# A change to a kernel

A Trainium2 kernel in raw Bass. Each change is traced through the code before it is run; then its result is given, and at the end why.

## The inputs

From the reference program:

~~~python
D_MODEL = 2048
BATCH = 1
SEQ = 256
DEPTH = 1
D_INNER_A = 3 * D_MODEL // 2
HEAD_DIM_A = 64
N_HEADS_A = D_INNER_A // HEAD_DIM_A
N_GROUPS_A = 8
HEADS_PER_GROUP = N_HEADS_A // N_GROUPS_A
D_STATE_A = 128
CONV_A = 4
CHUNK = 256
CONV_DIM_A = D_INNER_A + 2 * N_GROUPS_A * D_STATE_A
D_S5 = D_MODEL // 2
S5_GROUP = 16
N_GROUPS_S5 = D_S5 // S5_GROUP
S5_STATE = 64
D_FF = 256 * ((8 * D_MODEL // 3 + 255) // 256)
CONV_FFN = 3
EPS = 1e-6
DT_MIN = 1e-3
DT_MAX = 1e-1
EIG_MAX = -1e-4
IN_COLS = D_INNER_A + CONV_DIM_A + N_HEADS_A + D_S5 + 2 * D_MODEL
kernel_name = "hybrid_ssd_s5_gated_convffn"
~~~

The reference program's inputs, by name, type and shape:

~~~text
x: float32 [1, 256, 2048]
norm_mix_w: float32 [1, 2048]
w_in: float32 [1, 2048, 13360]
conv_a_w: float32 [1, 4, 5120]
conv_a_b: float32 [1, 5120]
dt_bias: float32 [1, 48]
a_log: float32 [1, 48]
d_a: float32 [1, 48]
norm_a_w: float32 [1, 3072]
w_proj_a: float32 [1, 3072, 2048]
s5_lam_re: float32 [1, 64, 64]
s5_lam_im: float32 [1, 64, 64]
s5_log_dt: float32 [1, 64]
s5_b_re: float32 [1, 64, 64, 16]
s5_b_im: float32 [1, 64, 64, 16]
s5_c_re: float32 [1, 64, 16, 64]
s5_c_im: float32 [1, 64, 16, 64]
s5_d: float32 [1, 1024]
w_s5_glu: float32 [1, 1024, 4096]
w_out: float32 [1, 2048, 2048]
norm_ffn_w: float32 [1, 2048]
w_up: float32 [1, 2048, 11264]
conv_ffn_w: float32 [1, 3, 11264]
conv_ffn_b: float32 [1, 11264]
w_down: float32 [1, 5632, 2048]
norm_final_w: float32 [2048]
~~~

## The kernel

This version passes the check below. Parts that the changes do not touch are left out, as marked.

~~~python
import math
from contextlib import ExitStack
import numpy as np
import concourse.bass as bass
from concourse import mybir
F32, F32R, I32 = mybir.dt.float32, mybir.dt.float32r, mybir.dt.int32
ALU, ACTF = mybir.AluOpType, mybir.ActivationFunctionType
ds = bass.ds
P = 128
L = 256
D_MODEL, D_INNER, D_S5, D_FF = 2048, 3072, 1024, 5632
HEADS, GROUPS = 48, 8
# ... lines 13 to 16 left out
KT = D_MODEL // P
S5T = 32
RING = 4
# ... lines 20 to 23 left out
UNIT0, GROUP0, N_UNITS, N_ALL = {}, {}, 0, 0
for _n, (_g, _q, _b) in PHASES.items():
    UNIT0[_n], GROUP0[_n] = N_UNITS, N_ALL
    N_UNITS, N_ALL = N_UNITS + _g * _q, N_ALL + _g
# ... lines 28 to 36 left out
TWO_PI = 6.2831850
class Tally:
    def __init__(self, eng, sem):
        self.eng, self.sem, self.n, self.i, self.per, self.start = eng, sem, 0, None, 0, 0
    def enter(self, i, per, first=0):
        self.i, self.per, self.first, self.start = i, per, first, self.n
    def leave(self, turns):
        assert self.n - self.start == self.per, f"{self.n - self.start} steps in a turn, not {self.per}"
        self.i, self.n = None, self.start + (turns - self.first) * self.per
# ... lines 46 to 51 left out
    def done(self, ins):
        self.begun(ins)
        self.hold()
def build_program(nc, a, out):
    ctx = ExitStack()
    with ctx:
        base = nc.sbuf_base + -nc.sbuf_base % 64
        room = nc.sbuf_usable_end - base
        K = 1024
# ... lines 61 to 67 left out
        act16 = at("act16", [P, KT, 2 * L], F32R, 48 * K)
        zx = at("zx", [P, 24, 2, L], F32, 80 * K)
# ... lines 70 to 73 left out
        gates = at("gates", [P, 32, L], F32, 128 * K)
        bc = at("bc", [P, GROUPS, 2, L], F32, 152 * K)
        xin = at("xin", [P, KT, L], F32, 152 * K)
        ub = at("ub", [P, 8, L], F32, 168 * K)
        h = at("h", [P, KT, L], F32, 168 * K)
        yb_hl = at("yb_hl", [P, 8, 2 * L], F32R, 181 * K)
# ... lines 80 to 92 left out
        s5p = at("s5p", [P, 21, S5T], F32, 120 * K)
# ... lines 94 to 96 left out
        W = 176 * K
# ... lines 98 to 104 left out
        dtt = at("dtt", [P, 2, HEADS], F32, W + 20480)
        dtw = at("dtw", [P, 7, L], F32, W)
        C = W + 21 * K
        hw = at("hw", [P, 2, L], F32, 189 * K)
        hsum = at("hsum", [P, 2, L], F32, C)
        tsum = at("tsum", [P, 2, L], F32, C + 2048)
# ... lines 111 to 114 left out
        rs = at("rs", [P, L], F32, C + 8832)
# ... lines 116 to 118 left out
        s5k = at("s5k", [P, 2, S5T], F32, C + 10368)
        dtp = at("dtp", [P, 3], F32, C + 10624)
        scr = nc.dram_tensor("decay_rows", (HEADS, L), F32).ap()
        psum = ctx.enter_context(nc.psum_tensor("psum", [P, 8, 512], F32))
# ... lines 123 to 127 left out
        DTT = psum[:, 5, 0:2 * HEADS].rearrange("p (s h) -> p s h", s=2)
# ... lines 129 to 133 left out
        hi_ready, lo_ready, unit_used, hsum_ready, sum_ready = map(
            sem, ("hi_ready", "lo_ready", "unit_used", "hsum_ready", "sum_ready"))
        dve_step, act_step, pool_step, const_ready = map(sem, ("dve_step", "act_step", "pool_step", "const_ready"))
        s5_square, s5_inv, dtp_in = sem("s5_square"), sem("s5_inv"), sem("dtp_in")
        xsq_used, xw_ready, xwhi_ready, xwlo_ready, u_ready, s5p_ready, hw_ready, hwhi_ready, hwlo_ready = map(
            sem, ("xsq_used", "xw_ready", "xwhi_ready", "xwlo_ready", "u_ready", "s5p_ready", "hw_ready", "hwhi_ready",
                  "hwlo_ready"))
        xsq_ready, sq_ready, sqacc_ready, ns_ready, rs_ready, v_ready, vhi_ready, vlo_ready = map(
            sem, ("xsq_ready", "sq_ready", "sqacc_ready", "ns_ready", "rs_ready", "v_ready", "vhi_ready", "vlo_ready"))
        dt_in, dt_exp, dt_row, dt_T, dt_v = map(sem, ("dt_in", "dt_exp", "dt_row", "dt_T", "dt_v"))
        iota_ready, angm_ready, tap_ready = map(sem, ("iota_ready", "angm_ready", "tap_ready"))
        th_ready, sincos, bu_ready, ang_ready, tab_ready, x5_ready, y5_ready, cz_ready, y5_out, y5_gelu, y5_hi, y5_lo = map(
            sem, ("th_ready", "sincos", "bu_ready", "ang_ready", "tab_ready", "x5_ready", "y5_ready", "cz_ready",
                  "y5_out", "y5_gelu", "y5_hi", "y5_lo"))
# ... lines 148 to 150 left out
        yz_ready, ysq_ready, yns_ready, yrs_ready, yv_ready, yhi_ready, ylo_ready = map(
            sem, ("yz_ready", "ysq_ready", "yns_ready", "yrs_ready", "yv_ready", "yhi_ready", "ylo_ready"))
        ga_sig, gb_sig, glu_sig, m_sum, m_hi, m_lo, conv2_done, silu2_done, f_sum, f_hi, f_lo = map(
            sem, ("ga_sig", "gb_sig", "glu_sig", "m_sum", "m_hi", "m_lo", "conv2_done", "silu2_done", "f_sum",
                  "f_hi", "f_lo"))
# ... lines 156 to 162 left out
        def _(sp):
# ... lines 164 to 186 left out
        def _(pool):
# ... lines 188 to 219 left out
            def horner(to, x, coefs):
                step.done(G.tensor_scalar(to, x, coefs[0], None, ALU.mult))
                for c in coefs[1:]:
                    both(to, to, c, x, ALU.add, ALU.mult)
            def mul(to, x, y, op=ALU.mult):
                step.done(G.tensor_tensor(to, x, y, op))
# ... lines 226 to 294 left out
            for n in range(2):
# ... lines 296 to 298 left out
                with pool.Fori(0, 8) as i:
                    pool.wait_ge(sqacc_ready, i + (9 * n + 1))
                    pool.wait_ge(sq_ready, i + (8 * n + 1))
                    nc.gpsimd.tensor_tensor(sqacc[:, :, :], sqacc[:, :, :], sq[:, :, :],
                                            ALU.add).then_inc(sqacc_ready, 1)
        @block.scalar
        def _(act):
            step = Tally(act, act_step)
            fn = nc.scalar.activation
            def split_hi(n, ahead=0):
                s = n % RING
                act.wait_ge(w_in[s], ahead * (16 // RING) + 16 * (n // RING + 1))
                if n >= RING:
                    act.wait_ge(unit_used, ahead + (n - RING + 1))
                fn(whi[:, s, :], raw[:, s, :], ACTF.Copy).then_inc(hi_ready, 1)
            def take_hsum(g, end, gi=0, ui=0):
                act.wait_ge(unit_used, ui + end)
                if g:
                    act.wait_ge(sum_ready, gi + g)
                tiles = slice(0, 2 if g else 1)
                fn(hsum[:, tiles, :], sums(g, 1)[:, tiles, :], ACTF.Copy).then_inc(hsum_ready, 1)
            def root(count, to):
                step.done(fn(rs[:, :], NS, ACTF.Ln, bias=EPS, scale=1.0 / count))
                fn(rs[:, :], rs[:, :], ACTF.Exp, scale=-0.5).then_inc(to, 1)
            def phase(name):
                groups, quads, per = PHASES[name]
                return groups // per, per, quads, UNIT0[name], GROUP0[name]
            def squares(c):
# ... lines 327 to 329 left out
                fn(xsq[:, c % 2], xin[:, 4 * c:4 * c + 4, :], ACTF.Square).then_inc(xsq_ready, 1)
            def weighed_hi(c):
                act.wait_ge(xw_ready, c + 1)
                fn(nw[:, 4 * c:4 * c + 4, 0:L], xin[:, 4 * c:4 * c + 4, :], ACTF.Copy).then_inc(xwhi_ready, 1)
# ... lines 334 to 338 left out
            squares(3)
            weighed_hi(2)
            split_hi(0)
# ... lines 342 to 370 stand in the diff
                step.done(fn(ang[:, 1, :], iota[:, :], ACTF.Identity, scale=f, bias=0.25))
                fn(angm[:, :, :], ang[:, :, :], ACTF.Identity, bias=MAGIC).then_inc(angm_ready, 1)
# ... lines 373 to 384 stand in the diff
                for t in range(2):
                    if name == "zx":
                        to, q = zx[:, ds(i * 4 + (r - 1 + t), 1), 1, :], i * 4 + (r - 1 + t)
                    else:
                        to, q = bc[:, ds(i * 4 + r, 1), t, :], i * 8 + (24 + 2 * r + t)
                    ins = fn(to.rearrange("p o n -> p (o n)"), cpad[:, t, 3:3 + L], ACTF.Identity,
                             scale=col("conv_a_w", q * 4 + 3), bias=col("conv_a_b", q))
# ... lines 392 to 397 stand in the diff
                    fn(to, to, ACTF.Silu).then_inc(z_done, 1)
                elif name == "zx":
                    act.wait_ge(conv_done, i * 2 + (r // 2 + 1))
                    act.nop(nofuse=True)
                    to = zx[:, ds(i * 4 + (r - 1), 2), 1, :]
                    fn(to, to, ACTF.Silu).then_inc(xbc_done, 1)
                else:
                    act.wait_ge(conv_done, i * per + (12 + r + 1))
                    to = bc[:, ds(i * 4 + r, 1), :, :].rearrange("p o c n -> p (o c) n")
# ... lines 407 to 439 stand in the diff
                step.leave(6)
            mixer_turn("bc", 0, 6, ("zx", 5, 3))
            mixer_turn("bc", 1, 7, ("bc", 0, 3))
            def group_root(g):
                act.wait_ge(yns_ready, g + 1)
                root(TPG * P, yrs_ready)
            def group_hi(g):
                act.wait_ge(yv_ready, g + 1)
                fn(y_hl[:, ds(g * TPG, TPG), 0:L], zx[:, ds(g * TPG, TPG), 1, :], ACTF.Copy).then_inc(yhi_ready, 1)
            def gate_turn(i, prev):
                _, per, quads, u0, g0 = phase("gate")
                def hi(j):
                    split_hi(u0 + j + RING, i * 8)
                def decay(half):
                    act.wait_ge(scan_ready, i * 2 + (half + 1))
                    fn(dec[half][:, :, :], dec[half][:, :, :], ACTF.Exp).then_inc(exp_ready, 1)
# ... lines 456 to 460 left out
                fn(bst[:, :], bc[:, ds(i, 1), 0, :].rearrange("p o n -> p (o n)"), ACTF.Copy).then_inc(staged, 1)
                fn(xst[:, :, :], zx[:, ds(i * TPG, TPG), 1, :], ACTF.Copy).then_inc(staged, 1)
# ... lines 463 to 484 left out
                fn(zx[:, ds(i * TPG, TPG), 0, :], zx[:, ds(i * TPG, TPG), 1, :], ACTF.Square).then_inc(ysq_ready, 1)
                take_hsum(g0 + 1, u0 + 8, i * 2, i * 8)
            gate_turn(0, None)
            with act.Fori(1, GROUPS) as i:
# ... lines 489 to 510 stand in the diff
            def merged_hi(g):
                act.wait_ge(m_sum, g + 1)
                fn(act16[:, ds(g, 1), 0:L], gates[:, ds(g, 1), :], ACTF.Copy).then_inc(m_hi, 1)
            def glu_turn(i, r, prev):
                _, per, quads, u0, g0 = phase("glu")
                to = gates[:, ds(i * 2 + (16 + r), 1), :]
                fn(to, to, ACTF.Sigmoid).then_inc(gb_sig, 1)
# ... lines 518 to 531 left out
            def weighed_h_hi(g):
                act.wait_ge(hw_ready, g + 1)
                act.nop(nofuse=True)
                fn(nw[:, ds(g * 2, 2), 0:L], hw[:, :, :], ACTF.Copy).then_inc(hwhi_ready, 1)
            def residual_phase(name, n, i, r, prev=None, last=False):
# ... lines 537 to 544 left out
                act.wait_ge(sum_ready, i * per + (g0 + r + 1))
                act.wait_ge(sqacc_ready, i * per + (9 * n + r + 1))
                fn(sq[:, :, :], h[:, ds(i * (2 * per) + 2 * r, 2), :], ACTF.Square).then_inc(sq_ready, 1)
# ... lines 548 to 559 left out
            def up_turn(i, r, prev, skip=0):
                _, per, quads, u0, g0 = phase("up")
# ... lines 562 to 589 left out
        def _(dve):
            step = Tally(dve, dve_step)
            V = nc.vector
            def split_lo(n, ahead=0):
                s = n % RING
                dve.wait_ge(hi_ready, ahead + (n + 1))
                V.tensor_tensor(wlo[:, s, :], raw[:, s, :], whi[:, s, :], ALU.subtract).then_inc(lo_ready, 1)
            def add_halves(to, g, gi=0):
                dve.wait_ge(hsum_ready, gi + (g + 1))
                tiles = slice(0, 2 if g else 1)
                V.tensor_tensor(to, sums(g, 0)[:, tiles, :], hsum[:, tiles, :], ALU.add).then_inc(sum_ready, 1)
            def wide_rs(n):
                return rs[:, :].rearrange("p (o n) -> p o n", o=1).to_broadcast([P, n, L])
            def horner(to, x, coefs):
                step.done(V.tensor_scalar(to, x, coefs[0], None, ALU.mult))
                for c in coefs[1:]:
                    step.done(V.scalar_tensor_tensor(to, to, c, x, ALU.add, ALU.mult))
            def mul(to, x, y, op=ALU.mult):
                step.done(V.tensor_tensor(to, x, y, op))
# ... lines 609 to 613 left out
            def weighed_lo(c):
                dve.wait_ge(xwhi_ready, c + 1)
                k = slice(4 * c, 4 * c + 4)
                V.tensor_tensor(nw[:, k, L:2 * L], xin[:, k, :], nw[:, k, 0:L], ALU.subtract).then_inc(xwlo_ready, 1)
# ... lines 618 to 625 left out
            split_lo(0)
            weighed_lo(3)
            for n in range(1, RING):
                split_lo(n)
# ... lines 630 to 677 stand in the diff
                V.scalar_tensor_tensor(ang[:, :, :], angm[:, :, :], MAGIC, ang[:, :, :], ALU.subtract,
                                       ALU.subtract).then_inc(ang_ready, 1)
            def s5_turn_back(r, count, first):
                if not first:
                    dve.wait_ge(x5_ready, count - 1)
                dve.wait_ge(tab_ready, count)
                dve.wait_ge(bu_ready, count)
                step.begun(V.tensor_tensor(rot1[:, :, :], BU[r % 2], cos2[r % 2], ALU.mult))
                step.begun(V.tensor_tensor(rot2[:, :, :], BU[r % 2], sin2[r % 2], ALU.mult))
            def s5_inputs(r, count, first):
                step.hold()
                if not (first and r < 2):
                    dve.wait_ge(y5_ready, count - 2)
                step.begun(V.tensor_tensor(st[r % 2][:, 0, :], rot1[:, 0, :], rot2[:, 1, :], ALU.add))
                step.begun(V.tensor_tensor(st[r % 2][:, 1, :], rot1[:, 1, :], rot2[:, 0, :], ALU.subtract))
# ... lines 693 to 701 left out
            def s5_states(r):
                step.hold()
                V.tensor_tensor(st[r % 2][:, 0, :], rot2[:, 0, :], rot3[:, 1, :], ALU.subtract)
                V.tensor_tensor(st[r % 2][:, 1, :], rot2[:, 1, :], rot3[:, 0, :], ALU.add).then_inc(x5_ready, 1)
            def conv_pair(to, tile, taps, w, b, ready, tap_done=False):
                for k in range(taps - (2 if tap_done else 1), -1, -1):
                    off = 3 - (taps - 1) + k
                    for t in range(2):
# ... lines 710 to 712 left out
                        else:
                            if not (tap_done and k == taps - 2):
                                step.hold(but=1)
                            ins = V.scalar_tensor_tensor(to[t], src, col(w, q * taps + k), to[t], ALU.mult, ALU.add)
                        if k or not t:
                            step.begun(ins)
                ins.then_inc(ready, 1)
            def s5_out(blk):
                dve.wait_ge(y5_ready, blk * 4 + 4)
                to = ub[:, ds(blk, 1), :].rearrange("p o n -> p (o n)")
# ... lines 723 to 735 stand in the diff
                else:
                    dve.wait_ge(tap_ready, i * per + (12 + r + 1))
                if name == "zx":
                    to = [zx[:, ds(i * 4 + (r - 1 + t), 1), 1, :].rearrange("p o n -> p (o n)") for t in range(2)]
                    conv_pair(to, i * 4 + (r - 1), 4, "conv_a_w", "conv_a_b", conv_done, True)
                else:
                    to = [bc[:, ds(i * 4 + r, 1), t, :].rearrange("p o n -> p (o n)") for t in range(2)]
                    conv_pair(to, i * 8 + (24 + 2 * r), 4, "conv_a_w", "conv_a_b", conv_done, True)
# ... lines 744 to 753 stand in the diff
                    before = (name, i, r - 1) if r else prev
# ... lines 755 to 773 stand in the diff
                            ins = V.tensor_copy(cz[rows, :, :, 16 * g:16 * g + 16],
                                                cfold[rows, :, ds(blk * 4, 4), :].rearrange("p c r n -> p r c n"))
                        ins.then_inc(cz_ready, 1)
                    s5_turn_on(r)
                    if not last:
                        s5_fractions(blk * 4 + (r + 2))
                    s5_states(r)
# ... lines 781 to 787 stand in the diff
                step.leave(6)
            mixer_turn("bc", 0, 6, ("zx", 5, 3))
            mixer_turn("bc", 1, 7, ("bc", 0, 3))
            def group_norm(g):
                dve.wait_ge(yrs_ready, g + 1)
                for k in range(TPG):
                    x = zx[:, ds(g * TPG + k, 1), 1, :].rearrange("p o n -> p (o n)")
                    ins = V.scalar_tensor_tensor(x, x, col("norm_a", g * TPG + k), rs[:, :], ALU.mult, ALU.mult)
                ins.then_inc(yv_ready, 1)
            def group_lo(g):
                q = ds(g * TPG, TPG)
                dve.wait_ge(yhi_ready, g + 1)
                V.tensor_tensor(y_hl[:, q, L:2 * L], zx[:, q, 1, :], y_hl[:, q, 0:L],
                                ALU.subtract).then_inc(ylo_ready, 1)
            def gate_turn(i, prev):
                _, per, quads, u0, g0 = phase("gate")
                def lo(j):
                    split_lo(u0 + j + RING, i * 8)
                def scan(half):
                    dve.wait_ge(dec_in[half], i * 32 + 32)
                    for k in range(HALF):
                        ins = V.tensor_tensor_scan(dec[half][:, k, :], dec[half][:, k, :], mask[:, :], 0.0,
                                                   ALU.add, ALU.mult)
                    ins.then_inc(scan_ready, 1)
                def blocks(half):
                    dve.wait_ge(exp_ready, i * 2 + (half + 1))
                    V.tensor_tensor(dec[half][:, :, :], dec[half][:, :, :],
                                    cbm[:, :].rearrange("p (o n) -> p o n", o=1).to_broadcast([P, HALF, ML]),
                                    ALU.mult).then_inc(m_ready, 1)
                lo(0)
                if prev is None:
                    group_sums("bc", 1, 3)
                    group_conv("bc", 1, 3)
# ... lines 821 to 826 stand in the diff
                for k in range(2):
                    ins = V.tensor_tensor(
                        xtok[:, k, :].rearrange("p (h n) -> p h n", h=HPG), XP[k].rearrange("p (h n) -> p h n", h=HPG),
# ... lines 830 to 841 stand in the diff
                lo(5)
                if prev is not None:
                    group_lo(prev)
                lo(6)
# ... lines 846 to 849 left out
                for k in range(TPG):
                    x = zx[:, ds(i * TPG + k, 1), 1, :].rearrange("p o n -> p (o n)")
                    ins = V.scalar_tensor_tensor(x, x, col("d_a", i * TPG + k), YY[k], ALU.mult, ALU.add)
                step.done(ins)
                q = ds(i * TPG, TPG)
                V.tensor_tensor(zx[:, q, 1, :], zx[:, q, 1, :], zx[:, q, 0, :], ALU.mult).then_inc(yz_ready, 1)
                lo(7)
                add_halves(gates[:, ds(i * 4 + 2, 2), :], g0 + 1, i * 2)
            gate_turn(0, None)
            with dve.Fori(1, GROUPS) as i:
# ... lines 860 to 881 stand in the diff
                mul(tsum[:, 0, :], tsum[:, 0, :], tsum[:, 1, :])
                mul(tsum[:, 0:1, :], tsum[:, 0:1, :], gb)
                V.tensor_tensor(ga, ga, tsum[:, 0:1, :], ALU.add).then_inc(m_sum, 1)
            def merged_lo(g):
                dve.wait_ge(m_hi, g + 1)
                to = act16[:, ds(g, 1), :]
                V.tensor_tensor(to[:, :, L:2 * L], gates[:, ds(g, 1), :], to[:, :, 0:L], ALU.subtract).then_inc(m_lo, 1)
            def glu_turn(i, r, prev):
                _, per, quads, u0, g0 = phase("glu")
# ... lines 891 to 906 left out
            def weigh_h(g):
                if not (isinstance(g, int) and g == 0):
                    dve.wait_ge(hwlo_ready, g)
                dve.wait_ge(sum_ready, g + (GROUP0["out"] + 1))
# ... lines 911 to 914 left out
            def weighed_h_lo(g):
                dve.wait_ge(hwhi_ready, g + 1)
                to = nw[:, ds(g * 2, 2), :]
                V.tensor_tensor(to[:, :, L:2 * L], hw[:, :, :], to[:, :, 0:L], ALU.subtract).then_inc(hwlo_ready, 1)
# ... lines 919 to 950 left out
            def up_turn(i, r, prev, skip=0):
                _, per, quads, u0, g0 = phase("up")
# ... lines 953 to 959 left out
                dve.wait_ge(sum_ready, i * 2 + (g0 + r + 1))
                dve.wait_ge(rs_ready, 2)
# ... lines 962 to 982 left out
            dve.wait_ge(sum_ready, N_ALL)
            dve.wait_ge(rs_ready, 3)
            for k in range(KT):
                ins = V.scalar_tensor_tensor(vn[:, k, :], h[:, k, :], col("norm_final", k), rs[:, :],
                                             ALU.mult, ALU.mult)
                if k % 4 == 3:
                    ins.then_inc(v_ready, 1)
        @block.tensor
        def _(pe):
            mm = nc.tensor.matmul
            def unit(name, r, q, act, i=0):
# ... lines 994 to 1001 stand in the diff
                    x = act[:, row + (KT if name == "down" and row >= KT else 0), :]
                    first, last = q == 0 and k == 0, q == quads - 1 and k == 3
                    for t in range(1 if name == "dt" else 2):
                        cols = slice(k * L + t * P, k * L + t * P + P)
                        mm(psum[:, b + t, :], whi[:, s, cols], x, start=first, stop=False)
                        ins = mm(psum[:, b + t, L:2 * L], wlo[:, s, cols], x[:, 0:L], start=False, stop=last)
                ins.then_inc(unit_used, 1)
# ... lines 1009 to 1013 left out
            for k in range(KT):
# ... lines 1015 to 1018 left out
                if k % 4 == 3:
                    ins.then_inc(ns_ready if c == 3 else xsq_used, 1)
# ... lines 1021 to 1027 stand in the diff
            pe.wait_ge(const_ready, 9)
            pe.wait_ge(dt_row, 1)
# ... lines 1030 to 1037 stand in the diff
                    ins = mm(YS5[32 * r:32 * r + 32], cz[:, r, k, :], st[r % 2][:, k, :], start=k == 0, stop=k == 1)
                ins.then_inc(y5_ready, 1)
            def mixer_turn(name, i, blk, prev):
                for r in range(4):
                    pe.wait_ge(b_in[r], blk * 32 + 32)
                    for k in range(2):
                        ins = mm(BU[r % 2][:, k, :], bz[:, r, k, :],
# ... lines 1045 to 1059 stand in the diff
                mixer_turn("bc", i, i + 6, i + 5)
            def group_squares(g):
                pe.wait_ge(ysq_ready, g + 1)
                ones_sum([zx[:, ds(g * TPG + t, 1), 0, :].rearrange("p o n -> p (o n)")
                          for t in range(TPG)]).then_inc(yns_ready, 1)
            def gate_turn(i, prev):
# ... lines 1066 to 1075 left out
                if prev is not None:
                    group_squares(prev)
                else:
# ... lines 1079 to 1084 stand in the diff
                mm(CB[:, 0:L], bst[:, 0:P], c, start=True, stop=True)
                mm(CB[:, L:ML], bst[:, P:L], c[:, P:L], start=True, stop=True).then_inc(cb_ready, 1)
                for k in range(2):
# ... lines 1088 to 1095 stand in the diff
                heads(1)
                unit("gate", 1, 2, act16, i)
                unit("gate", 1, 3, act16, i)
# ... lines 1099 to 1105 stand in the diff
                    for q in range(quads):
# ... lines 1107 to 1112 stand in the diff
            for name, src, ready, need in (("proj", y_hl, ylo_ready, lambda q: (4 * q + 3) // TPG + 1),
                                           ("glu", yb_hl, y5_lo, lambda q: 1),
                                           ("out", act16, m_lo, lambda q: 4 * q + 4),
# ... lines 1116 to 1122 left out
            ones_sum([sqacc[:, k, :] for k in range(2)]).then_inc(ns_ready, 1)
# ... lines 1124 to 1136 left out
def kernel(**inputs):
# ... lines 1138 to 1141 left out
    cut = np.cumsum([0, D_INNER, D_INNER, 1024, 1024, HEADS, D_S5, 2 * D_MODEL])
    z, x, b, c, dt, u, gate = (w_in[:, cut[k]:cut[k + 1]] for k in range(7))
# ... lines 1144 to 1176 left out
~~~

## The check

Each version is built for the chip and then run in the instruction-level simulator with its race detector on. The run must end, and the outputs must be finite and agree with the reference within bounds. A version can fail by a data race, a semaphore race, a deadlock, NaN or inf, wrong values, a read of memory that it has not written, or a refusal by the build. The simulator fills memory that was never written with NaN and refuses most reads of bytes that still belong to an earlier tile.

## Change 1, to the kernel above

~~~diff
--- before.py
+++ after.py
@@ -342,29 +342,35 @@
             weighed_hi(3)
             for n in range(1, RING):
                 split_hi(n)
-            act.wait_ge(ns_ready, 1)
-            root(D_MODEL, rs_ready)
             for j in range(4):
                 split_hi(RING + j)
             take_hsum(0, 4)
-            act.wait_ge(dtp_in, 16)
-            fn(dtp[0:HEADS, 2:3], dtp[0:HEADS, 1:2], ACTF.Exp).then_inc(dt_exp, 1)
-            act.wait_ge(dt_in, 1)
-            fn(dtw[0:HEADS, 2, :], dtw[0:HEADS, 1, :], ACTF.Exp).then_inc(dt_exp, 1)
-            act.wait_ge(th_ready, 1)
-            fn(s5p[:, 9, :], s5k[:, 0, :], ACTF.Sin, scale=TWO_PI).then_inc(sincos, 1)
-            fn(s5p[:, 10, :], s5k[:, 0, :], ACTF.Sin, scale=TWO_PI / 2).then_inc(sincos, 1)
-            turns, per, quads, u0, g0 = phase("u")
-            with act.Fori(0, turns) as i:
-                for r in range(per):
-                    for j in range(quads):
-                        split_hi(u0 + r * quads + j + RING, i * (per * quads))
-                        if j == 1:
-                            act.wait_ge(v_ready, i * 2 + (r + 1))
-                            act.nop(nofuse=True)
-                            q = ds(i * 8 + 4 * r, 4)
-                            fn(act16[:, q, 0:L], xin[:, q, :], ACTF.Copy).then_inc(vhi_ready, 1)
-                    take_hsum(g0 + r, u0 + (r + 1) * quads, i * per, i * (per * quads))
+            act.wait_ge(ns_ready, 1)
+            root(D_MODEL, rs_ready)
+            def group_hsum(name, i, r):
+                _, per, quads, u0, g0 = phase(name)
+                take_hsum(g0 + r, u0 + (r + 1) * quads, i * per, i * (per * quads))
+            def normed_hi(c):
+                act.wait_ge(v_ready, c + 1)
+                fn(act16[:, 4 * c:4 * c + 4, 0:L], xin[:, 4 * c:4 * c + 4, :], ACTF.Copy).then_inc(vhi_ready, 1)
+            for r in range(4):
+                for j in range(4):
+                    split_hi(UNIT0["u"] + r * 4 + j + RING)
+                    if r == 0 and j == 0:
+                        act.wait_ge(dtp_in, 16)
+                        fn(dtp[0:HEADS, 2:3], dtp[0:HEADS, 1:2], ACTF.Exp).then_inc(dt_exp, 1)
+                        act.wait_ge(dt_in, 1)
+                        fn(dtw[0:HEADS, 2, :], dtw[0:HEADS, 1, :], ACTF.Exp).then_inc(dt_exp, 1)
+                    if r == 0 and j == 3:
+                        act.wait_ge(th_ready, 1)
+                        fn(s5p[:, 9, :], s5k[:, 0, :], ACTF.Sin, scale=TWO_PI).then_inc(sincos, 1)
+                        fn(s5p[:, 10, :], s5k[:, 0, :], ACTF.Sin, scale=TWO_PI / 2).then_inc(sincos, 1)
+                    if r and j == 0:
+                        group_hsum("u", 0, r - 1)
+                    if r and j == 1:
+                        normed_hi(r - 1)
+                    if r == 3 and j == 2:
+                        normed_hi(3)
             def angles(tile):
                 f = s5k[:, 0, ds(tile, 1)]
                 step.begun(fn(ang[:, 0, :], iota[:, :], ACTF.Identity, scale=f))
@@ -373,12 +379,9 @@
             def sines(k, count):
                 act.wait_ge(ang_ready, count)
                 fn(tab[k][:, :, :], ang[:, :, :], ACTF.Sin, scale=-TWO_PI).then_inc(tab_ready, 1)
-            def group_hsum(name, i, r):
-                _, per, quads, u0, g0 = phase(name)
-                take_hsum(g0 + r, u0 + (r + 1) * quads, i * per, i * (per * quads))
             def group_tap(name, i, r):
                 _, per, quads, u0, g0 = phase(name)
-                if name == "zx" and r % 2 == 0:
+                if name == "u" or name == "zx" and r % 2 == 0:
                     return
                 act.wait_ge(sum_ready, i * per + (g0 + r + 1))
                 act.nop(nofuse=True)
@@ -392,6 +395,8 @@
                 ins.then_inc(tap_ready, 1)
             def group_silu(name, i, r):
                 _, per, quads, u0, g0 = phase(name)
+                if name == "u":
+                    return
                 if name == "zx" and r % 2 == 0:
                     act.wait_ge(sum_ready, i * per + (g0 + r + 1))
                     to = zx[:, ds(i * 4 + r, 2), 0, :]
@@ -407,33 +412,31 @@
                     fn(to, to, ACTF.Silu).then_inc(xbc_done, 1)
             def mixer_turn(name, i, blk, prev):
                 _, per, quads, u0, g0 = phase(name)
+                start = prev[0] == "u"
                 for r in range(per):
                     def hi(j):
                         split_hi(u0 + r * quads + j + RING, i * (per * quads))
                     before = (name, i, r - 1) if r else prev
                     last = name == "bc" and i == 1 and r == per - 1
-                    if before:
-                        group_hsum(*before)
+                    group_hsum(*before)
                     hi(0)
-                    if before:
-                        group_tap(*before)
+                    group_tap(*before)
                     if not last:
                         act.wait_ge(tab_ready, blk * 4 + (r + 1))
                         angles(blk * 4 + (r + 1))
                     hi(1)
-                    if before:
-                        group_silu(*before)
+                    group_silu(*before)
                     hi(2)
                     hi(3)
                     if not last:
-                        if before:
+                        if r or not start:
                             act.wait_ge(x5_ready, blk * 4 + r)
                         sines((r + 1) % 2, blk * 4 + (r + 2))
             act.wait_ge(iota_ready, 1)
             act.wait_ge(th_ready, 1)
             angles(0)
             sines(0, 1)
-            mixer_turn("zx", 0, 0, None)
+            mixer_turn("zx", 0, 0, ("u", 0, 3))
             with act.Fori(1, 6) as i:
                 step.enter(i, 8, 1)
                 mixer_turn("zx", i, i, ("zx", i - 1, 3))
@@ -489,22 +492,31 @@
                 step.enter(i, 1, 1)
                 gate_turn(i, i - 1)
                 step.leave(GROUPS)
-            group_root(GROUPS - 1)
-            group_hi(GROUPS - 1)
-            act.wait_ge(y5_out, 8)
-            fn(ub[:, :, :], ub[:, :, :], ACTF.Gelu_apprx_tanh).then_inc(y5_gelu, 1)
-            act.wait_ge(y5_gelu, 1)
-            act.wait_ge(ylo_ready, 8)
-            fn(yb_hl[:, :, 0:L], ub[:, :, :], ACTF.Copy).then_inc(y5_hi, 1)
-            act.wait_ge(sum_ready, GROUP0["proj"])
-            turns, per, quads, u0, g0 = phase("proj")
-            with act.Fori(0, turns) as i:
+            def proj_turn(i):
+                _, per, quads, u0, g0 = phase("proj")
+                start = isinstance(i, int)
                 for r in range(per):
-                    to = gates[:, ds(i * 4 + 2 * r, 2), :]
-                    fn(to, to, ACTF.Sigmoid).then_inc(ga_sig, 1)
                     for j in range(quads):
                         split_hi(u0 + r * quads + j + RING, i * (per * quads))
+                        if start and r == 0 and j == 0:
+                            group_root(GROUPS - 1)
+                        if start and r == 0 and j == 2:
+                            group_hi(GROUPS - 1)
+                        if j == 3:
+                            if start and r == 0:
+                                act.wait_ge(sum_ready, GROUP0["proj"])
+                            to = gates[:, ds(i * 4 + 2 * r, 2), :]
+                            fn(to, to, ACTF.Sigmoid).then_inc(ga_sig, 1)
+                    if start and r == 1:
+                        fn(ub[:, :, :], ub[:, :, :], ACTF.Gelu_apprx_tanh).then_inc(y5_gelu, 1)
                     take_hsum(g0 + r, u0 + (r + 1) * quads, i * per, i * (per * quads))
+                    if start and r == 1:
+                        act.wait_ge(y5_gelu, 1)
+                        act.wait_ge(ylo_ready, 8)
+                        fn(yb_hl[:, :, 0:L], ub[:, :, :], ACTF.Copy).then_inc(y5_hi, 1)
+            proj_turn(0)
+            with act.Fori(1, 4) as i:
+                proj_turn(i)
             def glu_sigmoid(g):
                 act.wait_ge(sum_ready, g + (GROUP0["glu"] + 1))
                 fn(tsum[:, 1, :], tsum[:, 1, :], ACTF.Sigmoid).then_inc(glu_sig, 1)
@@ -630,48 +642,81 @@
             for j in range(4):
                 split_lo(RING + j)
             add_halves(tsum[:, 0:1, :], 0)
-            dve.wait_ge(sum_ready, 1)
-            dve.wait_ge(rs_ready, 1)
-            mul(tsum[:, 0, :], tsum[:, 0, :], rs[:, :])
-            dve.wait_ge(dtp_in, 16)
             d = [dtw[0:HEADS, k, :] for k in range(7)]
-            step.done(V.tensor_scalar(d[0], tsum[0:HEADS, 0, :], dtp[0:HEADS, 0:1], None, ALU.add))
-            V.scalar_tensor_tensor(d[1], d[0], -1.0, d[0], ALU.mult, ALU.min).then_inc(dt_in, 1)
-            dve.wait_ge(dt_exp, 2)
-            step.done(V.tensor_scalar(d[3], d[2], 2.0, None, ALU.add))
-            step.done(V.reciprocal(d[3], d[3]))
-            mul(d[3], d[3], d[2])
-            mul(d[4], d[3], d[3])
-            horner(d[5], d[4], [1.0 / k for k in (13, 11, 9, 7, 5, 3)])
-            step.done(V.scalar_tensor_tensor(d[5], d[5], 1.0, d[3], ALU.add, ALU.mult))
-            step.done(V.tensor_scalar(d[0], d[0], 0.0, None, ALU.max))
-            step.done(V.scalar_tensor_tensor(d[6], d[5], 2.0, d[0], ALU.mult, ALU.add))
-            V.tensor_scalar(d[5], d[6], dtp[0:HEADS, 2:3], -1.0, ALU.mult, ALU.mult).then_inc(dt_row, 1)
+            def dt_inputs():
+                dve.wait_ge(sum_ready, 1)
+                dve.wait_ge(rs_ready, 1)
+                mul(tsum[:, 0, :], tsum[:, 0, :], rs[:, :])
+                dve.wait_ge(dtp_in, 16)
+                step.done(V.tensor_scalar(d[0], tsum[0:HEADS, 0, :], dtp[0:HEADS, 0:1], None, ALU.add))
+                V.scalar_tensor_tensor(d[1], d[0], -1.0, d[0], ALU.mult, ALU.min).then_inc(dt_in, 1)
+            def dt_quotient():
+                dve.wait_ge(dt_exp, 2)
+                step.done(V.tensor_scalar(d[3], d[2], 2.0, None, ALU.add))
+                step.done(V.reciprocal(d[3], d[3]))
+                mul(d[3], d[3], d[2])
+                mul(d[4], d[3], d[3])
+            def dt_series():
+                horner(d[5], d[4], [1.0 / k for k in (13, 11, 9, 7, 5, 3)])
+            def dt_rows():
+                step.done(V.scalar_tensor_tensor(d[5], d[5], 1.0, d[3], ALU.add, ALU.mult))
+                step.done(V.tensor_scalar(d[0], d[0], 0.0, None, ALU.max))
+                step.done(V.scalar_tensor_tensor(d[6], d[5], 2.0, d[0], ALU.mult, ALU.add))
+                V.tensor_scalar(d[5], d[6], dtp[0:HEADS, 2:3], -1.0, ALU.mult, ALU.mult).then_inc(dt_row, 1)
+            def normed(c):
+                x = xin[:, 4 * c:4 * c + 4, :]
+                V.tensor_tensor(x, x, wide_rs(4), ALU.mult).then_inc(v_ready, 1)
+            def normed_lo(c):
+                dve.wait_ge(vhi_ready, c + 1)
+                k = slice(4 * c, 4 * c + 4)
+                V.tensor_tensor(act16[:, k, L:2 * L], xin[:, k, :], act16[:, k, 0:L], ALU.subtract).then_inc(vlo_ready, 1)
+            def u_sums(r):
+                add_halves(ub[:, 2 * r:2 * r + 2, :], GROUP0["u"] + r)
+            def u_scaled(r):
+                dve.wait_ge(sum_ready, GROUP0["u"] + r + 1)
+                to = ub[:, 2 * r:2 * r + 2, :]
+                V.tensor_tensor(to, to, wide_rs(2), ALU.mult).then_inc(u_ready, 1)
+            def lo(j):
+                split_lo(UNIT0["u"] + j + RING)
+            lo(0)
+            dt_inputs()
+            lo(1)
+            dt_quotient()
+            lo(2)
+            dt_series()
+            lo(3)
+            dt_rows()
+            lo(4)
+            u_sums(0)
+            normed(0)
+            lo(5)
+            u_scaled(0)
+            lo(6)
+            normed_lo(0)
+            lo(7)
+            dve.wait_ge(s5_square, 1)
+            V.reciprocal(s5p[:, 15, :], s5p[:, 14, :]).then_inc(s5_inv, 1)
+            lo(8)
+            u_sums(1)
+            normed(1)
+            lo(9)
+            u_scaled(1)
+            lo(10)
+            normed_lo(1)
+            lo(11)
+            normed(2)
+            lo(12)
+            u_sums(2)
+            normed(3)
+            lo(13)
+            u_scaled(2)
+            normed_lo(2)
+            lo(14)
+            lo(15)
+            normed_lo(3)
             def phase(name):
                 groups, quads, per = PHASES[name]
                 return groups // per, per, quads, UNIT0[name], GROUP0[name]
-            dve.wait_ge(s5_square, 1)
-            V.reciprocal(s5p[:, 15, :], s5p[:, 14, :]).then_inc(s5_inv, 1)
-            turns, per, quads, u0, g0 = phase("u")
-            with dve.Fori(0, turns) as i:
-                step.enter(i, 0)
-                for r in range(per):
-                    x = xin[:, ds(i * 8 + 4 * r, 4), :]
-                    for j in range(quads):
-                        split_lo(u0 + r * quads + j + RING, i * (per * quads))
-                        if j == 0:
-                            V.tensor_tensor(x, x, wide_rs(4), ALU.mult).then_inc(v_ready, 1)
-                        if j == 2:
-                            dve.wait_ge(vhi_ready, i * 2 + (r + 1))
-                            to = act16[:, ds(i * 8 + 4 * r, 4), :]
-                            V.tensor_tensor(to[:, :, L:2 * L], x, to[:, :, 0:L], ALU.subtract).then_inc(vlo_ready, 1)
-                    to = ub[:, ds(i * 4 + 2 * r, 2), :]
-                    add_halves(to, g0 + r, i * per)
-                    dve.wait_ge(sum_ready, i * per + (g0 + r + 1))
-                    V.tensor_tensor(to, to, wide_rs(2), ALU.mult).then_inc(u_ready, 1)
-                step.leave(turns)
-            dve.wait_ge(dt_T, 1)
-            V.tensor_copy(dtt[:, :, :], DTT).then_inc(dt_v, 1)
             sin2, cos2 = [[tab[b][:, k:k + 1, :].to_broadcast([P, 2, L]) for b in range(2)] for k in range(2)]
             def s5_fractions(count):
                 dve.wait_ge(angm_ready, count)
@@ -723,13 +768,17 @@
                 V.scalar_tensor_tensor(to, to, col("s5_d", blk), YS5, ALU.mult, ALU.add).then_inc(y5_out, 1)
             def group_sums(name, i, r):
                 _, per, quads, u0, g0 = phase(name)
-                if name == "zx" and r % 2 == 0:
+                if name == "u":
+                    u_sums(3)
+                elif name == "zx" and r % 2 == 0:
                     add_halves(zx[:, ds(i * 4 + r, 2), 0, :], g0 + r, i * per)
                 else:
                     add_halves(cpad[:, :, 3:3 + L], g0 + r, i * per)
             def group_conv(name, i, r):
                 _, per, quads, u0, g0 = phase(name)
-                if name == "zx" and r % 2 == 0:
+                if name == "u":
+                    u_scaled(3)
+                if name == "u" or name == "zx" and r % 2 == 0:
                     return
                 if name == "zx":
                     dve.wait_ge(tap_ready, i * 2 + (r // 2 + 1))
@@ -744,10 +793,11 @@
             def cpad_free(name, i, r):
                 if name == "bc":
                     dve.wait_ge(conv_done, i * 4 + (12 + r + 1))
-                elif r % 2:
+                elif name == "zx" and r % 2:
                     dve.wait_ge(conv_done, i * 2 + (r // 2 + 1))
             def mixer_turn(name, i, blk, prev):
                 _, per, quads, u0, g0 = phase(name)
+                start = prev[0] == "u"
                 for r in range(per):
                     def lo(j):
                         split_lo(u0 + r * quads + j + RING, i * (per * quads))
@@ -755,19 +805,19 @@
                     last = name == "bc" and i == 1 and r == per - 1
                     tile = blk * 4 + r
                     lo(0)
-                    if before:
-                        group_sums(*before)
-                    s5_turn_back(r, blk * 4 + (r + 1), not before)
-                    if before:
-                        group_conv(*before)
-                    s5_inputs(r, blk * 4 + (r + 1), prev is None)
+                    group_sums(*before)
+                    s5_turn_back(r, blk * 4 + (r + 1), start and r == 0)
+                    group_conv(*before)
+                    s5_inputs(r, blk * 4 + (r + 1), start)
                     lo(1)
-                    if before:
-                        cpad_free(*before)
+                    if r == 0 and start:
+                        dve.wait_ge(dt_T, 1)
+                        V.tensor_copy(dtt[:, :, :], DTT).then_inc(dt_v, 1)
+                    cpad_free(*before)
                     s5_scan(r, tile)
                     lo(2)
                     if r == 0:
-                        if prev:
+                        if not start:
                             s5_out(blk - 1)
                         for g in range(2):
                             rows = slice(64 * g, 64 * g + 64)
@@ -781,7 +831,7 @@
                     lo(3)
             s5_fractions(1)
             dve.wait_ge(s5p_ready, 1)
-            mixer_turn("zx", 0, 0, None)
+            mixer_turn("zx", 0, 0, ("u", 0, 3))
             with dve.Fori(1, 6) as i:
                 step.enter(i, 4 * 8 + 2 * 5, 1)
                 mixer_turn("zx", i, i, ("zx", i - 1, 3))
@@ -821,6 +871,10 @@
                     s5_out(7)
                 scan(0)
                 lo(1)
+                if prev is None:
+                    lo(2)
+                    scan(1)
+                    lo(3)
                 dve.wait_ge(cb_ready, i + 1)
                 V.tensor_tensor(cbm[:, :], CB, mask_in[:, :], ALU.mult)
                 dve.wait_ge(xp_ready, i + 1)
@@ -830,12 +884,13 @@
                         dtt[:, k, ds(i * HPG, HPG)].rearrange("p (h o) -> p h o", o=1).to_broadcast([P, HPG, 64]),
                         ALU.mult)
                 step.done(ins)
-                lo(2)
-                scan(1)
+                if prev is not None:
+                    lo(2)
+                    scan(1)
+                blocks(0)
                 if prev is not None:
                     group_norm(prev)
-                blocks(0)
-                lo(3)
+                    lo(3)
                 add_halves(gates[:, ds(i * 4, 2), :], g0, i * 2)
                 blocks(1)
                 lo(4)
@@ -860,22 +915,28 @@
                 step.enter(i, 2, 1)
                 gate_turn(i, i - 1)
                 step.leave(GROUPS)
-            group_norm(GROUPS - 1)
-            group_lo(GROUPS - 1)
-            dve.wait_ge(y5_hi, 1)
-            V.tensor_tensor(yb_hl[:, :, L:2 * L], ub[:, :, :], yb_hl[:, :, 0:L], ALU.subtract).then_inc(y5_lo, 1)
-            turns, per, quads, u0, g0 = phase("proj")
-            with dve.Fori(0, turns) as i:
-                step.enter(i, 2)
+            def proj_turn(i):
+                _, per, quads, u0, g0 = phase("proj")
+                start = isinstance(i, int)
                 for r in range(per):
                     for j in range(quads):
                         split_lo(u0 + r * quads + j + RING, i * (per * quads))
+                        if start and r == 0 and j == 0:
+                            group_norm(GROUPS - 1)
+                        if start and r == 0 and j == 2:
+                            group_lo(GROUPS - 1)
                     add_halves(tsum[:, :, :], g0 + r, i * per)
                     dve.wait_ge(sum_ready, i * per + (g0 + r + 1))
                     dve.wait_ge(ga_sig, i * per + (r + 1))
                     to = gates[:, ds(i * 4 + 2 * r, 2), :]
                     mul(to, tsum[:, :, :], to)
-                step.leave(turns)
+            proj_turn(0)
+            dve.wait_ge(y5_hi, 1)
+            V.tensor_tensor(yb_hl[:, :, L:2 * L], ub[:, :, :], yb_hl[:, :, 0:L], ALU.subtract).then_inc(y5_lo, 1)
+            with dve.Fori(1, 4) as i:
+                step.enter(i, 2, 1)
+                proj_turn(i)
+                step.leave(4)
             def merge(g):
                 gb, ga = gates[:, ds(g + 16, 1), :], gates[:, ds(g, 1), :]
                 dve.wait_ge(glu_sig, g + 1)
@@ -994,8 +1055,8 @@
                 groups, quads, per = PHASES[name]
                 n, g = UNIT0[name] + r * quads + q, GROUP0[name] + r
                 pe.wait_ge(lo_ready, i * (per * quads) + (n + 1))
-                if q == 0 and g >= 1:
-                    pe.wait_ge(sum_ready, i * per + (g - 1 if g >= 2 else g))
+                if q == 0 and g + (i * per if isinstance(i, int) else 0) >= 2:
+                    pe.wait_ge(sum_ready, i * per + (g - 1))
                 s, b = n % RING, 2 * (g % 2)
                 for k in range(4):
                     row = 4 * q + k
@@ -1021,7 +1082,7 @@
             for q in range(4):
                 pe.wait_ge(xwlo_ready, q + 1)
                 unit("dt", 0, q, nw)
-            with pe.Fori(0, 2) as i:
+            for i in range(2):
                 for r in range(2):
                     for q in range(4):
                         unit("u", r, q, nw, i)
@@ -1030,8 +1091,7 @@
             for k in range(2):
                 ins = nc.tensor.transpose(DTT[:, k, :], dtw[0:HEADS, 6, k * P:k * P + P], ident[0:HEADS, 0:HEADS])
             ins.then_inc(dt_T, 1)
-            pe.wait_ge(u_ready, 4)
-            pe.wait_ge(vlo_ready, 4)
+            pe.wait_ge(u_ready, 1)
             def s5_product(r, tile):
                 pe.wait_ge(x5_ready, tile + 1)
                 for k in range(2):
@@ -1045,15 +1105,22 @@
                                  ub[:, ds(blk, 1), :].rearrange("p o n -> p (o n)"), start=True, stop=True)
                     ins.then_inc(bu_ready, 1)
                     for q in range(3):
+                        if prev is None and r == 0:
+                            pe.wait_ge(vlo_ready, q + 1)
                         unit(name, r, q, act16, i)
                     if r:
+                        if r == 1 and prev is None:
+                            pe.wait_ge(dt_v, 1)
                         if r == 1:
                             pe.wait_ge(cz_ready, blk + 1)
                         s5_product(r - 1, blk * 4 + (r - 1))
                     elif prev is not None:
                         s5_product(3, prev * 4 + 3)
+                    if prev is None and r == 0:
+                        pe.wait_ge(vlo_ready, 4)
                     unit(name, r, 3, act16, i)
             mixer_turn("zx", 0, 0, None)
+            pe.wait_ge(u_ready, 4)
             with pe.Fori(1, 6) as i:
                 mixer_turn("zx", i, i, i - 1)
             with pe.Fori(0, 2) as i:
@@ -1079,6 +1146,7 @@
                     unit("gate", 0, 1, act16, i)
                     s5_product(3, 31)
                     unit("gate", 0, 2, act16, i)
+                    unit("gate", 0, 3, act16, i)
                     pe.wait_ge(y5_out, 8)
                 pe.wait_ge(staged, i * 2 + 2)
                 c = bc[:, ds(i, 1), 1, :].rearrange("p o n -> p (o n)")
@@ -1088,8 +1156,9 @@
                     for t in range(TPG):
                         ins = nc.tensor.transpose(XP[k][:, t * P:t * P + P], xst[:, t, k * P:k * P + P], ident[:, :])
                 ins.then_inc(xp_ready, 1)
-                for q in range(1 if prev is not None else 3, 4):
-                    unit("gate", 0, q, act16, i)
+                if prev is not None:
+                    for q in range(1, 4):
+                        unit("gate", 0, q, act16, i)
                 unit("gate", 1, 0, act16, i)
                 heads(0)
                 unit("gate", 1, 1, act16, i)
@@ -1099,7 +1168,6 @@
             gate_turn(0, None)
             with pe.Fori(1, GROUPS) as i:
                 gate_turn(i, i - 1)
-            group_squares(GROUPS - 1)
             def plain_turn(name, i, src, ready=None, need=None):
                 groups, quads, per = PHASES[name]
                 for r in range(per):
@@ -1107,6 +1175,8 @@
                         if ready is not None and r == 0:
                             pe.wait_ge(ready, need(q))
                         unit(name, r, q, src, i)
+                        if name == "proj" and ready is not None and r == 0 and q == 0:
+                            group_squares(GROUPS - 1)
                         if name == "up" and ready is not None and r == 0 and q == 2:
                             pe.wait_ge(sqacc_ready, 9)
                             ones_sum([sqacc[:, k, :] for k in range(2)]).then_inc(ns_ready, 1)
~~~

### Trace

1. Hunks in order.
- Scalar front: the dt `take_hsum(0, 4)` precedes the root. The `u` loop is unrolled into 16 `split_hi`, with `dt_exp`, `sincos`, `normed_hi` (act16, `vhi_ready`) and the hsum copies placed inside. u group 3 moves to `mixer_turn`.
- Scalar mixer helpers: a `"u"` case; `prev` is always a tuple.
- Scalar proj: turn 0 is peeled; `group_root(7)`, `group_hi(7)`, Gelu and the yb_hl copy go inside it; `act.wait_ge(y5_out, 8)` is removed.
- Vector front: dt work is woven with `lo(0..15)`, `normed`, `u_sums`, `u_scaled`; the DTT copy (`dt_v`) moves to mixer r=0.
- Vector mixer: u group 3 is finished there.
- Vector gate: turn 0 does `lo(2)`, `scan(1)`, `lo(3)` before `cb_ready`; later turns put `blocks(0)` before `group_norm`.
- Vector proj: peeled likewise.
- Tensor: a new bank wait in `unit`, u unrolled, `u_ready` and `vlo_ready` staged, a `dt_v` wait, gate unit (0,3) earlier, `group_squares(7)` after proj unit 0.

2. Bank reuse in `unit`. dt is group 0 in banks 0-1; u is groups 1-4. For i=0 r=0, g=1 needs no wait, because banks 2-3 are fresh for accumulation. For i=0 r=1, g=2 waits `sum_ready` 1. For i=1 r=0 the sum is 1+2=3, so it waits 2+0=2. For i=1 r=1 it waits 2+1=3. Each value means that the group two back has been added. zx r=0 has g=5 and waits 4, so u group 2 (g=3) has left banks 2-3. The shorter waits are exact.

3. Does NS share those banks, now that group 1 may start early? NS is also filled during gate and up, while banks 0-3 cycle, and the root now lies before `split_hi(8)`. u units 4-7 can run before the root, but they write banks 2-3, and the later uses place NS outside the cycling banks. The NS definition is left out.

4. Front-end cycle, first trip. Scalar `split_hi(8)` waits `unit_used` 5, meaning u unit n=4, which needs `lo_ready` 5 from `split_lo(RING + j)`. Vector `lo(0)` takes n=8, then `dt_inputs` raises `dt_in`. Scalar, after j=0, waits exactly that and gives `dt_exp` 2. `dt_quotient` follows `lo(1)`; `dt_rows` follows `lo(3)`, n=11, whose hi is issued before the `th_ready` wait. The old code also waited `th_ready` before any u split, so a pool requirement for a u product is excluded.

5. Middle trip. Scalar r=1 j=0 gives hi 12 (`unit_used` 9, unit n=8, `sum_ready` 1), then hsum for u group 0 at `unit_used` 8. Vector `lo(4)` is n=12, then `u_sums(0)` makes `sum_ready` 2, and `normed(0)` makes `v_ready` 1. Scalar j=1 gives hi 13 and then `normed_hi(0)`, met. Vector `lo(5)`, `u_scaled(0)` on `sum_ready` 2, `lo(6)`, `normed_lo(0)` on `vhi_ready` 1 follow. At n=16 the unit n=12 wants `sum_ready` 2, present. No cycle.

6. Last trip. `split_hi(23)` waits `unit_used` 20, which is 4 dt plus 16 u units. `normed_hi(3)` wants `v_ready` 4, from `normed(3)` ahead of `lo(13)`. `normed_lo(3)` wants `vhi_ready` 4. Does Scalar now write `ang` while u still reads nw? No: the wait for 20 already covers every u unit before `angles(0)`.

7. Mixer turn 0. Tensor takes `u_ready` 1, and BU for blk 0 reads only `ub[:, ds(0, 1)]`, written by `u_scaled(0)`. Units q=0,1,2 read act16 rows 4q..4q+3 after `vlo_ready` q+1, and q=3 after 4. `u_ready` 4 comes before the Fori; `u_scaled(3)` runs in `group_conv` at r=0, needing `bu_ready` 1, which only needs `u_ready` 1. This closes among printed waits. A left-out SP or pool wait on `u_ready` or `dt_v` ahead of the first `b_in` or `s5p_ready` cannot be checked.

8. Could the later DTT read meet a Tensor write in bank 5? Vector copies DTT after `lo(1)`, needing hi 25 and `unit_used` 22. Tensor writes BU[0] and BU[1] with no `dt_v` wait, and YS5 after the added `pe.wait_ge(dt_v, 1)`. The earlier code ordered neither BU write after the copy: its r=0 units needed only lo 20-23, split before the copy. A BU in bank 5 would have been exposed there also; the BU map itself is left out. For YS5, the explicit wait and `cz_ready`, raised later on Vector, both order it.

9. Another lost order: `ang_ready` 1 used to follow `dt_T`; now `s5_fractions(1)` precedes it. Thus `sines(0, 1)` writes tab[0] possibly while Tensor transposes `dtw[0:HEADS, 6, ...]` (176K+6K to 176K+7K). Overlap depends on left-out addresses of tab. Writes to rot1 and rot2 wait `bu_ready`, issued after the transposes; the tensor page states that MATMULs complete in program order, and a transpose is one. Only tab[0] stays unsettled.

10. Helpers with the new name. `group_tap` and `group_silu` return for `"u"`; `group_conv` scales and returns; `cpad_free` tests `name == "zx"`. `s5_turn_back` skips `x5_ready` only for start at r=0, as before. `rs` is not rewritten until the gate, so `u_scaled(3)` reads the right one.

11. Gate turn 0. Tensor runs unit (0,3) before `y5_out` 8; its lo came from the last bc turn. So hi(3) at `unit_used` u0+4 no longer depends on `cb_ready`, and Vector's early `lo(3)` is fed. `scan(1)` waits `dec_in[1]`, and Tensor's CB path needs no Vector result behind that. In later turns `blocks(0)` needs `exp_ready`, whose `scan(0)` is already issued; it would jam only if Scalar placed `group_hi` before `decay(0)`, and that body is left out.

12. Proj. Quad 0 needs `ylo_ready` 2, quad 4 needs 7, quad 5 needs 8 (23//3+1, with TPG 3). `group_squares(7)` follows unit 0; Scalar issues hi after it and then `group_root(7)`. Vector `group_norm(7)` follows j=0 and `group_lo(7)` follows j=2, both before quad 5 is due. Unit q=5 needs lo u0+5, split at j=1. No cycle. The step count is `enter(i, 2, 1)` and `leave(4)`: two per turn, three turns.

13. Is Gelu unordered without `y5_out`? Tensor waits `y5_out` 8 in gate turn 0, and Scalar waits later `unit_used` values and `sum_ready` at `GROUP0["proj"]`, which Vector raises long after `s5_out(7)`. The order holds transitively. yb_hl (181K-197K) covers dtt at 196K and gate scratch; the kept `ylo_ready` 8 comes after the last Tensor squares and Vector gate work. y5_lo follows y5_hi before glu.

14. Weighing: printed waits close every cycle and reuse that they show. The riskiest new access is the late DTT read, closed for YS5 by `pe.wait_ge(dt_v, 1)`. Remaining doubt is the tab address and hidden SP, pool and Scalar gate lines; a race or deadlock there would be the likeliest failure. The forecast is a pass.

Verdict before the run: it passes the check (chance of passing: 73 in 100).

### Result

The version passed the check.

## Why change 1 passed

A near version deadlocked:

~~~text
DeadlockException: Deadlock detected!
simulate(): machine quiescent with 50 timeline(s) still parked — deadlock:
  core 0 I-10959: parked on SemWait { wait: SyncWait { sync_type: semaphore, id: 120, ant_name: Some("lo_ready"), wait_mode: sem_ge_reg, wait_value: None, wait_reg: Some("SP_tmp_201") }, receive_overhead_ns: 0 }
  core 0 I-11083: parked on SemWait { wait: SyncWait { sync_type: semaphore, id: 158, ant_name: Some("bu_ready"), wait_mode: sem_ge_reg, wait_value: None, wait_reg: Some("Pool_tmp_1625") }, receive_overhead_ns: 8 }
[cut]
~~~

From that version to this one:

~~~diff
--- before.py
+++ after.py
@@ -1056,6 +1056,6 @@
                 n, g = UNIT0[name] + r * quads + q, GROUP0[name] + r
                 pe.wait_ge(lo_ready, i * (per * quads) + (n + 1))
-                if q == 0 and g >= 1:
-                    pe.wait_ge(sum_ready, i * per + (g - 1 if g >= 2 else g))
+                if q == 0 and g + (i * per if isinstance(i, int) else 0) >= 2:
+                    pe.wait_ge(sum_ready, i * per + (g - 1))
                 s, b = n % RING, 2 * (g % 2)
                 for k in range(4):
@@ -1083,5 +1083,5 @@
                 pe.wait_ge(xwlo_ready, q + 1)
                 unit("dt", 0, q, nw)
-            with pe.Fori(0, 2) as i:
+            for i in range(2):
                 for r in range(2):
                     for q in range(4):
~~~

The easiest place to break was bank reuse at u's third group, because its predecessor's sum now comes later on Vector. Old code waited `sum_ready` i*per + 1 at `q == 0`, so with i=1, r=0 unit n=12 waited for 3. That third increment is `u_sums(1)`, which follows `lo(8)`, the split of n=16. `split_hi(16)` waits `unit_used` 13, which is unit n=12 itself; Scalar's `group_hsum("u", 0, 1)` also follows that split. This is a cycle on every schedule.

The passing line `pe.wait_ge(sum_ready, i * per + (g - 1))` asks for 2, which is `u_sums(0)`, placed after `lo(4)` (n=12) and needing only unit n=8. Two is enough, since banks alternate by `g % 2`. Unrolling matters too: with a register i the new test would see g=1 and drop the i=1 wait. The rule comes from the code.

Before the change the same wait for 3 was safe: `add_halves` followed the split of n=15, which needs only unit n=11.

The near run prints waits on `lo_ready` with an SP register and on `bu_ready` with a Pool register. Both likely lie downstream of the stalled unit; the printed part does not name `sum_ready`. Nothing was run on a chip.

The trace in hindsight. Steps 2 and 5 decided it: unit n=12 waits for 2, already raised by `u_sums(0)`, and the wait for n=16 is 3, from `u_sums(1)` after `lo(8)`, which needs only unit n=12.

Step 4 is false at "The old code also waited `th_ready` before any u split". The old Scalar code ran `split_hi(RING + j)`, n=4 to 7, before that wait, and those are u's first four units. Its exclusion therefore covers only splits from n=8 on.

Steps 3, 7, 8, 9 and 11 leaned on left-out lines: the NS and BU maps, Pool and SP waits, the `tab` address and Scalar's gate order. The pass shows no failure there under the check; it settles nothing about the chip.

To carry over. When a group's sum is moved later among the weight splits of a ring, recompute which unit the preceding split needs, and check that no bank wait of this unit or of an earlier one asks for that sum; two alternating bank pairs need only the sum of the group two back.
